# A change to a kernel

A Trainium2 kernel in Tile. Each change is traced through the code before it is run; then its result is given, and at the end why.

## The inputs

From the reference program:

~~~python
D_MODEL = 1024
BATCH = 1
SEQ = 1024
DEPTH = 2
GRID_W = 64
CTX_LEN = 256
D_FF = 4 * D_MODEL
EPS = 1e-6
N_EVEN = (DEPTH + 1) // 2
N_ODD = DEPTH // 2
MLSTM_HEADS = 6
MLSTM_DH = 128
D_A = MLSTM_HEADS * MLSTM_DH
D_B = D_MODEL - D_A
FNET_GROUPS = 4
FNET_GC = D_B // FNET_GROUPS
MLSTM_CHUNK = 64
QK_CONV_W = 3
EVEN_IN = 4 * D_A + 4 * MLSTM_HEADS + D_B
DIFF_HEADS = 6
DIFF_DH = 64
DIFF_DV = 2 * DIFF_DH
D_C = DIFF_HEADS * DIFF_DV
D_D = D_MODEL - D_C
CONV_W = 31
ODD_IN = 3 * D_C + 2 * D_D
Q_BLOCK = 128
ROPE_BASE = 10000.0
kernel_name = "hybrid_mlstm_fnet_diffattn_conformer_dit"
_first_inputs = setup_inputs
_narrow_inputs = setup_inputs
~~~

The reference program's inputs, by name, type and shape:

~~~text
x: float32 [1, 1024, 1024]
c: float32 [1, 1024]
ctx: float32 [1, 256, 1024]
c_ctx: float32 [1024]
w_mod: float32 [2, 1024, 6144]
b_mod: float32 [2, 6144]
g_norm: float32 [2, 2, 1024]
w_in_even: float32 [1, 1024, 3352]
b_gate: float32 [1, 24]
w_qk_conv: float32 [1, 3, 1536]
g_mlstm_head: float32 [1, 768]
w_out_even: float32 [1, 1024, 1024]
w_in_odd: float32 [1, 1024, 2816]
lam_p: float32 [1, 4, 64]
g_subln: float32 [1, 128]
w_dw: float32 [1, 31, 256]
g_conv_ln: float32 [1, 256]
b_conv_ln: float32 [1, 256]
w_out_odd: float32 [1, 1024, 1024]
w_ff1: float32 [2, 1024, 4096]
w_ff2: float32 [2, 4096, 1024]
g_final: float32 [1024]
~~~

## The kernel

This version passes the check below. Parts that the changes do not touch are left out, as marked.

~~~python
import math
from contextlib import ExitStack, nullcontext
import numpy as np
import concourse.bass as bass
from concourse import mybir
from concourse.masks import make_identity
F32 = mybir.dt.float32
F32R = mybir.dt.float32r
AF = mybir.ActivationFunctionType
ALU = mybir.AluOpType
PSUM = bass.MemoryType.PSUM
DRAM = bass.MemoryType.DRAM
ADD, SUB, MUL, MAX, MIN = ALU.add, ALU.subtract, ALU.mult, ALU.max, ALU.min
P = 128
D = 1024
KT = D // P
T_LAT, T_CTX = 1024, 256
NTOK = T_LAT + T_CTX
NCH = NTOK // P
EPS = 1e-6
TBS = [(0, 512), (512, 512), (1024, 256)]
HB = 3
V_C, V_CC, V_GN, V_BM, V_CONV, V_GH, V_GS, V_DW, V_LNG, V_LNB, V_GF = (
    0, 8, 16, 48, 144, 180, 186, 187, 249, 251, 253)
NVEC = 261
def body(tc, A, out):
    with ExitStack() as es:
        trunk(tc, es, A, out)
def flat(t):
    return t.rearrange("p a b c -> p (a b c)")
def trunk(tc, es, A, out):
    nc = tc.nc
    act, dve, pool, pe, sp = nc.scalar, nc.vector, nc.gpsimd, nc.tensor, nc.sync
    cst = es.enter_context(tc.tile_pool(name="cst", bufs=1))
    wp = es.enter_context(tc.tile_pool(name="wp", bufs=1))
    ap_ = es.enter_context(tc.tile_pool(name="acts", bufs=1))
    psa = es.enter_context(tc.tile_pool(name="psa", bufs=3, space=PSUM))
    psb_stack = es.enter_context(ExitStack())
    cur = {"psb": psb_stack.enter_context(tc.tile_pool(name="psb", bufs=4, space=PSUM))}
    dram = es.enter_context(tc.tile_pool(name="dram", bufs=1, space=DRAM))
    def f(ap):
        return ap.bitcast(F32)
    ident = cst.tile([P, P], F32, name="ident")
    make_identity(nc, ident)
    ones = cst.tile([P, P], F32, name="ones")
    nc.any.memset(ones, 1.0)
    oneD = cst.tile([P, 1], F32, name="oneD")
    nc.any.memset(oneD, 1.0 / D)
    vec = cst.tile([P, NVEC], F32, name="vec")
    sp.dma_start(vec, A["vec"])
    def col(i):
        return vec[:, i:i + 1]
    def acc(w=512):
        t = psa.tile([P, 512], F32, tag="acc", name="acc")
        return t[:, :w]
    def aux(name="aux"):
        return cur["psb"].tile([P, 512], F32, tag="aux", name=name)
    def lone():
        return cur["psb"].tile([P, 512], F32, tag="lone", bufs=1, name="lone")
    def wstage(src, shape):
        st = wp.tile([P, 1024], F32, tag="st", bufs=3, name="st")
        n = int(np.prod(shape))
        v = st[:, :n]
        if len(shape) == 2:
            v = v.rearrange("p (a b) -> p a b", b=shape[1])
        sp.dma_start(v, src)
        return v
    nsplit = [0]
    def wsplit(v, shape, pl=None, tag="wa", bufs=3):
        pl = pl or wp
        n = int(np.prod(shape))
        hi = pl.tile([P, 1024], F32R, tag=tag + "h", bufs=bufs, name=tag + "h")[:, :n]
        lo = pl.tile([P, 1024], F32R, tag=tag + "l", bufs=bufs, name=tag + "l")[:, :n]
        if len(shape) == 2:
            hi = hi.rearrange("p (a b) -> p a b", b=shape[1])
            lo = lo.rearrange("p (a b) -> p a b", b=shape[1])
        act.copy(hi, v)
        dve.tensor_sub(lo, v, f(hi))
        return hi, lo
    def wload(src, shape, pl=None, tag="wa", bufs=3):
        return wsplit(wstage(src, shape), shape, pl, tag, bufs)
    def actpair(tb, pl=None, pre="a", bufs=(32, 16)):
        pl = pl or ap_
        w = TBS[tb][1]
        t, b = (pre + "5", bufs[0]) if w == 512 else (pre + "2", bufs[1])
        hi = pl.tile([P, w], F32R, tag=t, bufs=b, name=t)
        lo = pl.tile([P, w], F32R, tag=t, bufs=b, name=t)
        return hi, lo
    def mm3(ps, lhs, rhs, first, last):
        (lh, ll), (rh, rl) = lhs, rhs
        pe.matmul(ps, lh, rh, start=first, stop=False)
        pe.matmul(ps, lh, rl, start=False, stop=False)
        pe.matmul(ps, ll, rh, start=False, stop=last)
    def proj(ps, w, h, order=range(KT)):
        for n, k in enumerate(order):
            mm3(ps, (w[0][:, k, :], w[1][:, k, :]), h[k], n == 0, n == KT - 1)
    sT = cst.tile([P, KT, 32], F32, name="sT")
    nc.any.memset(sT, 0.0)
    th = cst.tile([P, 16], F32, name="th")
    act.activation(th, vec[:, V_C:V_C + 16], AF.Tanh, scale=0.5)
    cs_ = cst.tile([P, 16], F32, name="cs_")
    dve.scalar_tensor_tensor(cs_, th, 1.0, vec[:, V_C:V_C + 16], ADD, MUL)
    dve.tensor_scalar(sT[:, :, 0], cs_[:, 0:8], 0.5, None, MUL)
    dve.tensor_scalar(sT[:, :, 1], cs_[:, 8:16], 0.5, None, MUL)
    mod = cst.tile([P, 2, 6, 8, 2], F32, name="mod")
    def mod_steps(l, ch, st_fn, nt=8):
        ps = lone()
        for t0 in range(0, 8, nt):
            for k in range(KT):
                st = st_fn(A["w_mod"][l, k, :, ch, t0 * P:(t0 + nt) * P])
                v = st.rearrange("p (t j i) -> p t j i", j=4, i=32)
                for j in range(4):
                    pe.matmul(ps[32 * j:32 * j + 32, t0 * 32:(t0 + nt) * 32], sT[:, k, :], v[:, :, j, :],
                              start=(k == 0), stop=(k == KT - 1), tile_position=(0, 32 * j))
                if k < KT - 1 or t0 + nt < 8:
                    yield
        mt = cst.tile([P, 256], F32, tag="mt", bufs=1, name="mt")
        dve.transpose(mt, ps[:, 0:256])
        b = vec[:, V_BM + (l * 6 + ch) * 8:V_BM + (l * 6 + ch) * 8 + 8]
        for s in range(2):
            dve.tensor_add(mod[:, l, ch, :, s], mt[:, s:256:32], b)
        yield
    def mod_chunk(l, ch, st_fn):
        for _ in mod_steps(l, ch, st_fn):
            pass
    AB = cst.tile([P, 4, 8, 2], F32, name="AB")
    def mod_affine(l, n):
        g = vec[:, V_GN + (2 * l + n) * 8:V_GN + (2 * l + n) * 8 + 8]
        for s in range(2):
            dve.scalar_tensor_tensor(AB[:, 2 * l + n, :, s], mod[:, l, 3 * n + 1, :, s], 1.0, g, ADD, MUL)
    def sq_acc(tmp, x, k, tot):
        w = x.shape[-1]
        if k == 0:
            act.activation(tot[:, :w], x, AF.Square)
        else:
            s = tmp()
            act.activation(s[:, :w], x, AF.Square)
            dve.tensor_add(tot[:, :w], tot[:, :w], s[:, :w])
    nhalf = cst.tile([P, 4], F32, name="nhalf")
    nc.any.memset(nhalf, -0.5)
    def rstd_of(tot, w, scale_col, aux=aux):
        n = w // P
        pr = aux()
        for j in range(n):
            pe.matmul(pr[:, j:j + 1], tot[:, j * P:(j + 1) * P], scale_col, start=True, stop=True)
        r4 = cst.tile([P, 4], F32, tag="r4", bufs=2, name="r4")
        dve.tensor_scalar(r4[:, :n], pr[:, :n], EPS, None, ADD)
        q4 = cst.tile([P, 4], F32, tag="q4", bufs=2, name="q4")
        pool.tensor_tensor(q4[:, :n], r4[:, :n], nhalf[:, :n], ALU.pow)
        dg = cst.tile([P, 4, P], F32, tag="dg", bufs=1, name="dg")
        for j in range(n):
            dve.tensor_scalar(dg[:, j, :], ident, q4[:, j:j + 1], None, MUL)
        pe.matmul(pr[:, :w], ones, dg[:, :n, :], start=True, stop=True)
        return pr
    def norm_apply(tmp, x, r, l, n, k, s, tb):
        w = x.shape[-1]
        t = tmp()[:, :w]
        b = mod[:, l, 3 * n, k, s:s + 1]
        dve.scalar_tensor_tensor(t, x, AB[:, 2 * l + n, k, s:s + 1], r[:, :w], MUL, MUL)
        hi, lo = actpair(tb)
        act.activation(hi, t, AF.Identity, bias=b)
        dve.scalar_tensor_tensor(lo, t, b, f(hi), ADD, SUB)
        return hi, lo
    hT = {}
    with tc.tile_pool(name="start", bufs=1) as p0, tc.tile_pool(name="startw", bufs=1) as p0w:
        xs = {(k, tb): p0.tile([P, TBS[tb][1]], F32, name=f"x{k}_{tb}") for tb in (0, 1, 2) for k in range(KT)}
        def tmp():
            return p0.tile([P, 512], F32, tag="tmp", bufs=8, name="tmp")
        def st0(src):
            t = p0w.tile([P, 1024], F32, tag="wm", bufs=6, name="wm")
            sp.dma_start(t, src)
            return t
        def load_xs(tb):
            o, w = TBS[tb]
            for k in range(KT):
                sp.dma_start(xs[k, tb], A["xT"][:, k, o:o + w])
# ... lines 177 to 181 left out
        load_xs(2)
        mod_affine(0, 0)
        for tb in (0, 1, 2):
            o, w = TBS[tb]
            tot = p0.tile([P, 512], F32, tag="tot", bufs=2, name="tot")
            for k in range(KT):
                sq_acc(tmp, xs[k, tb], k, tot)
            r = rstd_of(tot, w, oneD)
            for k in range(KT):
                hT[k, tb] = norm_apply(tmp, xs[k, tb], r, 0, 0, k, 1 if tb == 2 else 0, tb)
    rb = dram.tile([3, NCH, 2, 2, 2, P], F32, name="rb")
    dc = dram.tile([12, NCH], F32, name="dc")
    hraw = dram.tile([6, P, NTOK], F32, name="hraw")
    og = dram.tile([6, P, NTOK], F32, name="og")
    yf = dram.tile([2, P, NTOK], F32, name="yf")
    csw = cst.tile([P, 3, NCH, 12], F32, name="csw")
    decb = cst.tile([P, 12, NCH], F32, name="decb")
    cwh = cst.tile([P, 36], F32, name="cwh")
    dve.tensor_scalar(cwh, vec[:, V_CONV:V_CONV + 36], 0.5, None, MUL)
    ghh = cst.tile([P, 6], F32, name="ghh")
    dve.tensor_scalar(ghh, vec[:, V_GH:V_GH + 6], 0.5, None, MUL)
    def tok(c):
        tb, off = (c // 4, c % 4 * P) if c < 8 else (2, (c - 8) * P)
        return tb, off
    QS = P ** -0.5
    with ExitStack() as em, ExitStack() as eg:
        pm = em.enter_context(tc.tile_pool(name="mixa", bufs=1, reuse_waits="tile"))
        pf4 = eg.enter_context(tc.tile_pool(name="four", bufs=1, side="right", reuse_waits="tile"))
        pg = eg.enter_context(tc.tile_pool(name="gate", bufs=1, reuse_waits="tile"))
        G = pf4.tile([P, NCH, 24], F32, name="G")
        chd = pg.tile([P, 2, P], F32, name="chd")
        sp.dma_start(chd, A["chd"])
        bg = pf4.tile([P, 24], F32, name="bg")
        sp.dma_start(bg, A["b_gate"].partition_broadcast(P))
        fh = pf4.tile([P, NCH, 256], F32R, name="fh")
        fl = pf4.tile([P, NCH, 256], F32R, name="fl")
# ... lines 218 to 228 left out
        LI = pg.tile([P, NCH, 64], F32, name="LI")
        LF = pg.tile([P, NCH, 64], F32, name="LF")
# ... lines 231 to 236 left out
        def g12(name):
            return pg.tile([P, NCH, 2, 6], F32, name=name)
# ... lines 239 to 252 left out
        def rows(name):
            return pg.tile([64, NTOK], F32, name=name)
        RI, RF, M, F_ = rows("RI"), rows("RF"), rows("M"), rows("F_")
        for src, dst in ((LI, RI), (LF, RF)):
# ... lines 257 to 262 left out
        def rv(t, a, b):
            return t[32:64, b - 1::-1] if a == 0 else t[32:64, b - 1:a - 1:-1]
        def scan(o, d0, d1, init, op0, op1):
            dve.tensor_tensor_scan(o, d0, d1, init, op0, op1)
# ... lines 267 to 274 left out
        mn, mp, fl_, dcy = (pg.tile([64, NCH], F32, name=n) for n in ("mn", "mp", "fl_", "dcy"))
# ... lines 276 to 286 left out
        dve.tensor_sub(fl_, fl_, mn)
        def ch(t):
            return t.rearrange("p (c t) -> p c t", t=P)
        def columns(q, src):
            for c0 in (0, 8):
                n = min(8, NCH - c0)
                ps = aux("pst")
                for c in range(c0, c0 + n):
                    pe.transpose(ps[:, (c - c0) * 64:(c - c0 + 1) * 64], src[:, c * P:(c + 1) * P],
                                 ident[0:64, 0:64])
                v = ps[:, :n * 64].rearrange("p (c d x) -> p c d x", d=2, x=32)
                dve.tensor_copy(csw[:, q, c0:c0 + n, :].rearrange("p c (d x) -> p c d x", d=2),
                                v[:, :, :, 0:6])
        def to_rb(kind, t):
            for d in range(2):
                for g in range(3):
                    a = 32 * d + 2 * g
                    sp.dma_start(rb[g, :, kind, d].rearrange("c h t -> h c t"), ch(t)[a:a + 2])
# ... lines 305 to 313 left out
        for q, src in ((2, M), (0, RI), (1, RF)):
# ... lines 315 to 318 left out
        def qk_tile(dst, h, hh, wcol):
            w = wload(A["w_qk0"][wcol], (KT, P))
            u = pm.tile([P, NTOK + 4], F32, tag="u", bufs=1, name="u")
# ... lines 322 to 328 left out
            for tb, (o, n) in enumerate(TBS):
                b = o if tb < 2 else o + 2
                y = pm.tile([P, 512], F32, tag="cy", bufs=2, name="cy")[:, :n]
                t = pm.tile([P, 512], F32, tag="ct", bufs=2, name="ct")[:, :n]
# ... lines 333 to 338 left out
        def qk_proj(g, which):
            t = {}
            for tb, (o, n) in enumerate(TBS):
                tg, b = ("qk5", 6) if n == 512 else ("qk2", 3)
                t[tb] = pm.tile([P, 2, n], F32, tag=tg, bufs=b, name=tg)
            for hh in range(2):
                qk_tile(t, 2 * g + hh, hh, 6 * which + 2 * g + hh)
            return t
        k0 = qk_proj(0, 1)
# ... lines 348 to 355 left out
        def chan(zs, W, o0):
            n = W // 2
            for m in range(2):
                z0, y1 = (pm.tile([P, 512], F32, tag="ct", bufs=2, name="ct") for _ in range(2))
                z1, y0 = (pm.tile([P, 512], F32, tag="cy", bufs=2, name="cy") for _ in range(2))
# ... lines 361 to 382 left out
        pb = em.enter_context(tc.tile_pool(name="mixb", bufs=1, reuse_waits="tile"))
        def v_proj0(g):
            v = {}
            wv = [wload(A["w_v0"][g][:, a:a + 4, :], (4, 256)) for a in (0, 4)]
            for c in (9, 8, 7, 6, 5, 4, 3, 2, 1, 0):
                tb, off = tok(c)
                ps = acc(256)
                for kk in range(KT):
                    w = wv[kk // 4]
                    mm3(ps, tuple(t[:, off:off + P] for t in hT[kk, tb]),
                        (w[0][:, kk % 4, :], w[1][:, kk % 4, :]), kk == 0, kk == KT - 1)
                v[c] = pb.tile([P, 2, P + 1], F32, tag="v", bufs=13, name="v")
                nc.any.memset(v[c][:, :, P:P + 1], 1.0)
                act.copy(v[c][:, :, 0:P], ps.rearrange("p (h d) -> p h d", d=P))
            return v
        def pv3(t):
            return t[:, 0:2 * (P + 1)].rearrange("p (h d) -> p h d", d=P + 1)
        def stm(src):
            t = pb.tile([P, 512], F32, tag="stm", bufs=2, name="stm")
            sp.dma_start(t, src)
            return t
        def all_mods():
            for l, c in [(0, 2), (0, 4), (0, 3), (0, 5)] + [(1, c) for c in (1, 0, 2, 4, 3, 5)]:
                yield from mod_steps(l, c, stm, 4)
        mods = all_mods()
        def mods_on(n):
            for _ in range(n):
                next(mods, None)
        def st_update(g, c, d, k, v, old):
            tb, off = tok(c)
            pk = aux("pk")
            kw = pb.tile([P, 2, P], F32, tag="kw", bufs=2, name="kw")
            for hh in range(2):
                pe.transpose(pk[:, hh * P:(hh + 1) * P], k[tb][:, hh, off:off + P], ident)
            for hh in range(2):
                j = 6 * d + 2 * g + hh
                act.activation(kw[:, hh, :], pk[:, hh * P:(hh + 1) * P], AF.Copy, scale=csw[:, 1, c, j:j + 1])
            pu = aux("pu")
            for hh in range(2):
                pe.matmul(pv3(pu)[:, hh, :], kw[:, hh, :], v[c][:, hh, :], start=True, stop=True)
            new = pb.tile([P, 2, P + 1], F32, tag="c" + "fb"[d], bufs=(3, 10)[d], name="c" + "fb"[d])
            if old is None:
                act.copy(new, pv3(pu))
            else:
                for hh in range(2):
                    j = 6 * d + 2 * g + hh
                    dve.scalar_tensor_tensor(new[:, hh, :], old[:, hh, :], decb[:, j, c:c + 1], pv3(pu)[:, hh, :],
                                             MUL, ADD)
            return new
        def mlstm(g, q, k, v):
# ... lines 433 to 441 left out
            for c in order_f:
                tb, off = tok(c)
                bc = pb.tile([P, 2, 2, 2, P], F32, tag="bc", bufs=2, name="bc")
                sp.dma_start(bc, rb[g, c].partition_broadcast(P))
                E = pb.tile([P, 2, 2, P], F32, tag="E", bufs=2, name="E")
# ... lines 447 to 458 left out
                qs = pb.tile([P, 2, 2, P], F32, tag="qs", bufs=2, name="qs")
# ... lines 460 to 475 left out
                dd = pb.tile([P, 2, 2], F32, tag="dd", bufs=2, name="dd")
# ... lines 477 to 480 left out
                ht = pb.tile([P, 2, P], F32, tag="ht", bufs=2, name="ht")
                jk = pb.tile([P, P], F32, tag="jk", bufs=1, name="jk")
                ss = pb.tile([P, 2], F32, tag="ss", bufs=2, name="ss")
# ... lines 484 to 489 left out
                rs = pb.tile([P, 2], F32, tag="rs", bufs=2, name="rs")
                pool.tensor_tensor(rs, ss, nhalf[:, 0:2], ALU.pow)
                ph = aux("ph")
                ho = pb.tile([P, 2, P], F32, tag="ho", bufs=2, name="ho")
# ... lines 494 to 500 left out
        def o_tile(w, h, tb):
            o, n = TBS[tb]
            ps = acc(n)
            proj(ps, w, [hT[k, tb] for k in range(KT)])
            t = pm.tile([P, 512], F32, tag="ct", bufs=2, name="ct")[:, :n]
            act.activation(t, ps, AF.Tanh, scale=0.5)
            sp.dma_start(og[h, :, o:o + n], t)
        qk = (q0, k0)
        for g in range(3):
            v = v_proj0(g)
            mlstm(g, *qk, v)
            if g < 2:
                k0 = qk_proj(g + 1, 1)
                qk = (qk_proj(g + 1, 0), k0)
        mods_on(160)
        mod_affine(0, 1)
        mod_affine(1, 0)
        mod_affine(1, 1)
        for h in range(3):
            w = wload(A["w_o0"][h], (KT, P))
            for tb in (0, 1, 2):
                o_tile(w, h, tb)
        wo = [wload(A["w_o0"][h], (KT, P)) for h in (3, 4, 5)]
        for tb in (0, 1, 2):
            for h in (3, 4, 5):
                o_tile(wo[h - 3], h, tb)
    def strm(tb):
        return 1 if tb == 2 else 0
    class Res:
        def __init__(self, l, tmp):
            self.l, self.tmp, self.x, self.tot, self.bank = l, tmp, {}, {}, lone
        def update(self, ps, ch, fo, tb, norm, seg=None):
            xt, s = self.x[fo, tb], strm(tb)
            if seg:
                xt = xt[:, seg[1]:seg[1] + seg[2]]
            with tc.high_priority():
                dve.scalar_tensor_tensor(xt, ps, mod[:, self.l, ch, fo, s:s + 1], xt, MUL, ADD)
            if norm:
                key = seg or tb
                if fo == 0:
                    self.tot[key] = self.tmp()
                with tc.high_priority() if seg else nullcontext():
                    sq_acc(self.tmp, xt, fo, self.tot[key])
        def out_mm(self, w, cat, fo, tb, order):
            ps = acc(TBS[tb][1])
            proj(ps, w, [cat[k, tb] for k in range(KT)], order)
            self.update(ps, 2, fo, tb, True)
        def norm2(self, tb):
            r = rstd_of(self.tot[tb], TBS[tb][1], oneD, self.bank)
            return lambda: {(k, tb): norm_apply(self.tmp, self.x[k, tb], r, self.l, 1, k, strm(tb), tb) for k in range(KT)}
    def mlp(res, pf, pw, p2, tbs, h2, segs, finish, pre, lead):
        l = res.l
        nh = A["ff1"].shape[1]
        first = nh % HB or HB
        blocks = [list(range(first))] + [list(range(b, b + HB)) for b in range(first, nh, HB)]
        def load(hd, w1, w2):
            if hd not in w1:
                w1[hd] = wload(A["ff1"][l, hd], (KT, P))
            if hd not in w2:
                w2[hd] = wload(A["ff2"][l, hd], (1024,), pw, "wb")
        def up(w1, tb):
            n = TBS[tb][1]
            ps = acc(n)
            proj(ps, w1, [h2[k, tb] for k in range(KT)])
            r = pf.tile([P, 512], F32, tag="s5", bufs=13, name="s5")[:, :n]
            act.activation(r, ps, AF.Relu)
            act.activation(r, r, AF.Square)
            hi, lo = actpair(tb, p2 if tb == 2 else pf, "s", (13, 6))
            act.copy(hi, r)
            dve.tensor_sub(lo, r, f(hi))
            return hi, lo
        def down(blk, w2, s, fo, seg, norm):
            tb, a, n = seg
            ps = aux("ff2")[:, :n]
            for j, hd in enumerate(blk):
                mm3(ps, tuple(t[:, fo * P:(fo + 1) * P] for t in w2[hd]), tuple(t[:, a:a + n] for t in s[hd, tb]),
                    j == 0, j == len(blk) - 1)
            res.update(ps, 5, fo, tb, norm, seg if norm else None)
        def ups(blk, w1, w2, s, tb):
            for hd in blk:
                load(hd, w1, w2)
                s[hd, tb] = up(w1[hd], tb)
        torder = list(dict.fromkeys(g[0] for g in segs))
        w1, w2, s = {}, {}, {}
        for i, tb in enumerate(torder):
            for bi, blk in enumerate(blocks[:lead]):
                if lead > 1:
                    w1, w2, s = {}, {}, {}
                ups(blk, w1, w2, s, tb)
                if bi == 0 and i + 1 < len(torder):
                    pre[torder[i + 1]]()
                for fo in range(KT):
                    down(blk, w2, s, fo, (tb, 0, TBS[tb][1]), False)
        for blk in blocks[lead:-1]:
            w1, w2, s = {}, {}, {}
            for hd in blk:
                load(hd, w1, w2)
                for tb in tbs:
                    s[hd, tb] = up(w1[hd], tb)
            for fo in range(KT):
                for tb in tbs:
                    down(blk, w2, s, fo, (tb, 0, TBS[tb][1]), False)
        blk, late = blocks[-1], []
        w1, w2, s = {}, {}, {}
        two = len(torder) == 2
        ups(blk, w1, w2, s, torder[0])
        for i, tb in enumerate(torder):
            if i + 1 < len(torder):
                ups(blk[:1] if two else blk, w1, w2, s, torder[i + 1])
            elif two:
                ups(blk[1:], w1, w2, s, tb)
            for fn in late:
                fn()
            late = []
            for seg in segs:
                if seg[0] == tb:
                    for fo in range(KT):
                        down(blk, w2, s, fo, seg, True)
                        if fo == 3:
# ... lines 620 to 625 left out
    def split_act(t, tb):
        hi, lo = actpair(tb)
        act.copy(hi, t)
        dve.tensor_sub(lo, t, f(hi))
        return hi, lo
    def cat0(k, tb):
        o, w = TBS[tb]
        st = wp.tile([P, 1024], F32, tag="st", bufs=3, name="st")
        a = st[:, :w]
        if k < 6:
            b = st[:, 512:512 + w]
            sp.dma_start(a, hraw[k, :, o:o + w])
            sp.dma_start(b, og[k, :, o:o + w])
            dve.scalar_tensor_tensor(a, b, 1.0, a, ADD, MUL)
        else:
            sp.dma_start(a, yf[k - 6, :, o:o + w])
        return split_act(a, tb)
    xd = dram.tile([P, KT, T_LAT], F32, name="xd")
    h1 = {}
    with ExitStack() as ef:
        pfw, pfx, pf, pfy = (ef.enter_context(tc.tile_pool(name=n, bufs=1, reuse_waits="tile"))
                             for n in ("ffw0", "ffx0", "ff0", "ffy0"))
        def tmp():
            return pf.tile([P, 512], F32, tag="s5", bufs=13, name="s5")
        res = Res(0, tmp)
        cat = {}
        order = (6, 7, 0, 1, 2, 3, 4, 5)
        ws = [wload(A["w_out0"][fo], (KT, P)) for fo in range(2)]
        for tb in (0, 1, 2):
            for k in order:
                cat[k, tb] = cat0(k, tb)
        for tb in (0, 1, 2):
            o, w = TBS[tb]
            for k in range(KT):
                tg, b = ("x5", 8) if tb < 2 else ("x2", 4)
                res.x[k, tb] = (pfx if tb == 1 or tb == 2 and k < 4 else pfy).tile([P, w], F32, tag=tg, bufs=b, name=tg)
        for fo in range(5):
            w = ws[fo] if fo < 2 else wload(A["w_out0"][fo], (KT, P))
            for tb in (0, 1, 2):
                o, n = TBS[tb]
# ... lines 666 to 669 left out
        h2, late = {}, {}
        for tb in (0, 2, 1):
            for fo in range(5, 8):
                res.out_mm(wl[fo - 5], cat, fo, tb, order)
            if tb == 2:
                h2.update(late[0]())
            late[tb] = res.norm2(tb)
        pre = {tb: lambda tb=tb: h2.update(late[tb]()) for tb in (1, 2)}
        def fin0(seg, r):
            tb, o, w = seg[0], *TBS[seg[0]]
            def apply():
                for k in range(KT):
                    if tb < 2:
                        sp.dma_start(xd[:, k, o:o + w], res.x[k, tb])
                    h1[k, tb] = norm_apply(tmp, res.x[k, tb], r, 1, 0, k, strm(tb), tb)
            return apply
        mlp(res, pf, pfw, pfy, (0, 1, 2), h2, [(tb, 0, TBS[tb][1]) for tb in (0, 2, 1)], fin0, pre, 1)
    lam_init = 0.8 - 0.6 * math.exp(-0.3 * 1)
    ha = dram.tile([6, P, T_LAT], F32, name="ha")
    yd = dram.tile([2, P, T_LAT], F32, name="yd")
    qd = dram.tile([3, 4, 2, 2, 32, T_LAT], F32R, name="qd")
    kd = dram.tile([3, 4, 2, 2, 32, NTOK], F32R, name="kd")
    e1, er = ExitStack(), ExitStack()
    pv = e1.enter_context(tc.tile_pool(name="val1", bufs=1, reuse_waits="tile"))
    pm = e1.enter_context(tc.tile_pool(name="mix1", bufs=1, reuse_waits="tile"))
    pc = er.enter_context(tc.tile_pool(name="proj1", bufs=1, side="right", reuse_waits="tile"))
    psb_stack.close()
    psb2 = e1.enter_context(tc.tile_pool(name="psb2", bufs=2, space=PSUM, reuse_waits="tile"))
    cur["psb"] = psb2
    pss = e1.enter_context(tc.tile_pool(name="pss", bufs=3, space=PSUM, reuse_waits="tile"))
    dwh = pv.tile([P, 62], F32, name="dwh")
    dve.tensor_scalar(dwh, vec[:, V_DW:V_DW + 62], 0.5, None, MUL)
    lnh = pv.tile([P, 4], F32, name="lnh")
    dve.tensor_scalar(lnh, vec[:, V_LNG:V_LNG + 4], 0.5, None, MUL)
    gsl = pv.tile([P, 1], F32, name="gsl")
    dve.tensor_scalar(gsl, col(V_GS), 1.0 - lam_init, None, MUL)
    one256 = pv.tile([P, P], F32, name="one256")
    nc.any.memset(one256, 1.0 / 256)
    lp = pv.tile([P, 4, 64], F32, name="lp")
    sp.dma_start(lp, A["lam_p"].partition_broadcast(P))
    lq = pv.tile([P, 2, 64], F32, name="lq")
    dve.tensor_mul(lq[:, 0, :], lp[:, 0, :], lp[:, 1, :])
    dve.tensor_mul(lq[:, 1, :], lp[:, 2, :], lp[:, 3, :])
    ls = pv.tile([P, 2], F32, name="ls")
    dve.tensor_reduce(ls, lq, mybir.AxisListType.X, ADD)
    act.activation(ls, ls, AF.Exp)
    nlam = pv.tile([P, 1], F32, name="nlam")
    dve.tensor_sub(nlam, ls[:, 1:2], ls[:, 0:1])
    dve.tensor_scalar(nlam, nlam, -lam_init, None, ADD)
    def hk(tb):
        return [h1[k, tb] for k in range(KT)]
    z = []
    def glu(m):
        wg = wload(A["w_glu"][2 + m], (KT, P))
        wa = wload(A["w_glu"][m], (KT, P))
        u = pc.tile([P, T_LAT + 30], F32, tag="uz", bufs=3, name="uz")
        nc.any.memset(u[:, 0:15], 0.0)
        nc.any.memset(u[:, T_LAT + 15:], 0.0)
        for tb in (0, 1):
            o = TBS[tb][0]
            pg_, pa_ = acc(), acc()
            proj(pg_, wg, hk(tb))
            t = pc.tile([P, 512], F32, tag="rt", bufs=3, name="rt")
            act.activation(t, pg_, AF.Tanh, scale=0.5)
            proj(pa_, wa, hk(tb))
            dve.scalar_tensor_tensor(u[:, 15 + o:15 + o + 512], t, 1.0, pa_, ADD, MUL)
        return u
    def conv(m, u):
        zm = pc.tile([P, T_LAT + 30], F32, tag="uz", bufs=3, name="uz")[:, 0:T_LAT]
        dve.tensor_scalar(zm, u[:, 0:T_LAT], dwh[:, m:m + 1], None, MUL)
        for j in range(1, 31):
            dve.scalar_tensor_tensor(zm, u[:, j:j + T_LAT], dwh[:, 2 * j + m:2 * j + m + 1], zm, MUL, ADD)
        z.append(zm)
    def layernorm_silu():
        for tb in (0, 1):
            o = TBS[tb][0]
            pmn = acc()
            for m in range(2):
                pe.matmul(pmn, one256, z[m][:, o:o + 512], start=(m == 0), stop=(m == 1))
            zt = pc.tile([P, 512], F32, tag="rt", bufs=3, name="rt")
            tq = pc.tile([P, 512], F32, tag="rt", bufs=3, name="rt")
            for m in range(2):
                dve.tensor_sub(z[m][:, o:o + 512], z[m][:, o:o + 512], pmn)
                act.activation(tq if m else zt, z[m][:, o:o + 512], AF.Square)
            dve.tensor_add(zt, zt, tq)
            r = rstd_of(zt, 512, one256[:, 0:1], acc)
            for m in range(2):
                v = z[m][:, o:o + 512]
                dve.tensor_mul(v, v, r)
                act.activation(v, v, AF.Identity, scale=lnh[:, m:m + 1], bias=lnh[:, 2 + m:3 + m])
                t = pc.tile([P, 512], F32, tag="rt", bufs=3, name="rt")
                act.activation(t, v, AF.Tanh)
                dve.scalar_tensor_tensor(v, t, 1.0, v, ADD, MUL)
                sp.dma_start(yd[m, :, o:o + 512], v)
    def to_stack(dst, g, half, t, o, n, sc):
        hi = pc.tile([P, 512], F32R, tag="rh", bufs=2, name="rh")[:, :n]
        lo = pc.tile([P, 512], F32R, tag="rh", bufs=2, name="rh")[:, :n]
        act.activation(hi, t, AF.Copy, scale=sc)
        dve.scalar_tensor_tensor(lo, t, sc, f(hi), MUL, SUB)
        for kind, s in ((0, hi), (1, lo)):
            sp.dma_start(f(dst[g, :, kind, half, :, o:o + n]), f(s))
    def rope_proj(g, q):
        w = [wload(A["w_qk1"][q, g, half], (KT, P)) for half in range(2)]
        dst, sc = (kd, 1.0) if q else (qd, 0.125)
        for tb in ((0, 1, 2) if q else (0, 1)):
            o, n = TBS[tb]
            pA, pB = acc(n), acc(n)
            proj(pA, w[0], hk(tb))
            proj(pB, w[1], hk(tb))
            t = [pc.tile([P, 512], F32, tag="rt", bufs=3, name="rt")[:, :n] for _ in range(3 if tb < 2 else 2)]
            if tb == 2:
                act.copy(t[0], pA)
                act.copy(t[1], pB)
                to_stack(dst, g, 0, t[0], o, n, sc)
                to_stack(dst, g, 1, t[1], o, n, sc)
                continue
            c_, s_ = (pc.tile([P, 512], F32, tag=x, bufs=1, name=x) for x in ("rc", "rs"))
            sp.dma_start(c_, A["rope"][0, :, o:o + n])
            sp.dma_start(s_, A["rope"][1, :, o:o + n])
            dve.tensor_mul(t[0], pA, c_)
            dve.tensor_mul(t[1], pB, s_)
            dve.tensor_sub(t[2], t[0], t[1])
            dve.tensor_mul(t[0], pA, s_)
            dve.tensor_mul(t[1], pB, c_)
            to_stack(dst, g, 0, t[2], o, n, sc)
            dve.tensor_add(t[0], t[0], t[1])
            to_stack(dst, g, 1, t[0], o, n, sc)
    def v_proj(g):
        wv = [wload(A["w_v1"][g][:, a:a + 4, :], (4, 256)) for a in (0, 4)]
        v = {}
        for c in (0, 1, 2, 3, 8, 9, 4, 5, 6, 7):
            tb, off = tok(c)
            ps = acc(256)
            for kk in range(KT):
                w = wv[kk // 4]
                mm3(ps, tuple(t[:, off:off + P] for t in h1[kk, tb]),
                    (w[0][:, kk % 4, :], w[1][:, kk % 4, :]), kk == 0, kk == KT - 1)
            vt = pv.tile([P, 256], F32, tag="v", bufs=13, name="v")
            act.copy(vt, ps)
            v[c] = vt
        return v
    SEG = ((0, 512), (512, 512), (1024, 256))
    AX = mybir.AxisListType.X
    def attention(g, v, tb_major):
        K, Q = {}, {}
        its = [(0, 0), (1, 0), (1, 1), (0, 1)] if tb_major else [(hh, tb) for hh in (0, 1) for tb in (0, 1)]
        for hh, tb in its:
            o = TBS[tb][0]
            for m in range(2):
                if (hh, m) not in K:
                    K.pop((1 - hh, m), None)
                    K[hh, m] = pm.tile([P, NTOK], F32R, tag="K", bufs=3, name="K")
                    sp.dma_start(f(K[hh, m]), f(kd[g, 2 * hh + m].rearrange("a b i t -> (a b i) t")))
                Q[m] = pm.tile([P, 2, 512], F32R, tag="Q", bufs=3, name="Q")
                for kind in range(2):
                    src = qd[g, 2 * hh + m, kind].rearrange("b i t -> (b i) t")[:, o:o + 512]
                    for dup in range(2):
                        sp.dma_start(f(Q[m][64 * dup:64 * dup + 64, kind, :]), f(src))
            for qb in range(4):
                p = []
                Z = pt.tile([P, 2, 3], F32, tag="Z", bufs=3, name="Z")
                for m in range(2):
                    S, mx = [], pt.tile([P, 3], F32, tag="mx", bufs=3, name="mx")
                    for i, (a, n) in enumerate(SEG):
                        s_ = acc(n) if tb_major and tb == 0 and m else pss.tile([P, 512], F32, tag="S", name="S")[:, :n]
                        for kind in range(2):
                            pe.matmul(s_, Q[m][:, kind, qb * P:(qb + 1) * P], K[hh, m][:, a:a + n],
                                      start=(kind == 0), stop=(kind == 1))
                        dve.tensor_reduce(mx[:, i:i + 1], s_, AX, MAX)
                        S.append(s_)
                    nm = pt.tile([P, 1], F32, tag="nm", bufs=3, name="nm")
                    dve.tensor_reduce(nm, mx, AX, MAX, negate=True)
                    e = pt.tile([P, NTOK], F32, tag=f"p{m}", bufs=2, name=f"p{m}")
                    for i, (a, n) in enumerate(SEG):
                        act.activation(e[:, a:a + n], S[i], AF.Exp, bias=nm, accum_out=Z[:, m, i:i + 1])
                    p.append(e)
                zs = pt.tile([P, 4], F32, tag="zs", bufs=3, name="zs")
                dve.tensor_reduce(zs[:, 0:2], Z, AX, ADD)
                dve.reciprocal(zs[:, 2:4], zs[:, 0:2])
                c1 = pt.tile([P, 1], F32, tag="c1", bufs=2, name="c1")
# ... lines 850 to 852 left out
                for c0 in (0, 4, 8):
# ... lines 854 to 857 left out
                    aT = pt.tile([P, 512], F32, tag="aT", bufs=3, name="aT")
                    act.copy(aT[:, :n * P], pT[:, :n * P])
                    po = aux("po") if po is None else po
                    for c in range(c0, c0 + n):
                        pe.matmul(po[:, 0:P], aT[:, (c - c0) * P:(c - c0 + 1) * P], v[c][:, hh * P:(hh + 1) * P],
                                  start=(c == 0), stop=(c == NCH - 1))
                ob = pt.tile([P, P], F32, tag="ob", bufs=2, name="ob")
                ss = pt.tile([P, 2], F32, tag="ss", bufs=2, name="ss")
# ... lines 866 to 869 left out
                act.activation(ob, po[:, 0:P], AF.Copy, scale=ss[:, 1:2])
                pe.transpose(po[:, P:2 * P], ob, ident)
                oo = pt.tile([P, P], F32, tag="oo", bufs=2, name="oo")
                act.activation(oo, po[:, P:2 * P], AF.Copy, scale=gsl)
                t0 = o + qb * P
                sp.dma_start(ha[2 * g + hh, :, t0:t0 + P], oo)
    pt = e1.enter_context(tc.tile_pool(name="att", bufs=1, reuse_waits="tile"))
    def qk_proj1(g):
        rope_proj(g, 1)
        rope_proj(g, 0)
    v = v_proj(0)
    u = [glu(0)]
    qk_proj1(0)
    conv(0, u[0])
    attention(0, v, False)
    u.append(glu(1))
    qk_proj1(1)
    v = v_proj(1)
    conv(1, u[1])
    attention(1, v, False)
    layernorm_silu()
    qk_proj1(2)
    v = v_proj(2)
    er.close()
    attention(2, v, True)
    def cat1(k, tb):
        o, w = TBS[tb]
        a = wp.tile([P, 1024], F32, tag="st", bufs=3, name="st")[:, :w]
        sp.dma_start(a, (ha[k] if k < 6 else yd[k - 6])[:, o:o + w])
        return split_act(a, tb)
    px = es.enter_context(tc.tile_pool(name="x0", bufs=1, side="right", reuse_waits="tile"))
    order = (6, 7, 0, 1, 2, 3, 4, 5)
    res = Res(1, lambda: px.tile([P, 512], F32, tag="t", bufs=5, name="t"))
    cat, h2 = {}, {}
    def load_x(pl, tb):
        o, w = TBS[tb]
        for k in range(KT):
            res.x[k, tb] = pl.tile([P, w], F32, tag="x", bufs=8, name="x")
            sp.dma_start(res.x[k, tb], xd[:, k, o:o + w])
    def out_rows(tb):
        for k in order:
            cat[k, tb] = cat1(k, tb)
        for fo in range(KT):
            res.out_mm(wload(A["w_out1"][fo], (KT, P)), cat, fo, tb, order)
        h2.update(res.norm2(tb)())
    res.bank = aux
    load_x(px, 0)
    out_rows(0)
    e1.close()
    psb3 = es.enter_context(tc.tile_pool(name="psb3", bufs=4, space=PSUM, reuse_waits="tile"))
    cur["psb"] = psb3
    res.bank = lone
    pfw, pfx, pf = (es.enter_context(tc.tile_pool(name=n, bufs=1, reuse_waits="tile")) for n in ("ffw1", "ffx1", "ff1"))
    load_x(pfx, 1)
    def fin1(seg, r):
        tb, a, n = seg
        o = TBS[tb][0] + a
        def apply():
            for k in range(KT):
                t = res.x[k, tb][:, a:a + n]
                dve.scalar_tensor_tensor(t, t, col(V_GF + k), r[:, :n], MUL, MUL)
                sp.dma_start(out[:, k, o:o + n], t)
        return apply
    mlp(res, pf, pfw, None, (0, 1), h2, [(0, 0, 512), (1, 0, 256), (1, 256, 256)], fin1, {1: lambda: out_rows(1)}, 2)
def fourier_tables():
    def pos(T):
        t, k = np.arange(T)[:, None], np.arange(T // 2)[None, :]
        ang = 2 * np.pi * ((t * k) % T) / T
        c, s = np.cos(ang), np.sin(ang)
        s[:, 0] = 1.0 - 2.0 * (np.arange(T) % 2)
        return (np.concatenate([c, s], axis=1) / np.sqrt(T)).astype(np.float32)
    j = np.arange(64)
    ang = 2 * np.pi * (np.outer(j, j) % 64) / 64
    chd = np.zeros((P, 2, P), np.float32)
    for q, m in enumerate((np.cos(ang), np.sin(ang))):
        chd[0:64, q, 0:64] = chd[64:, q, 64:] = (m / 8.0).astype(np.float32)
    return pos(T_LAT).reshape(8, P, 1024), pos(T_CTX).reshape(2, P, 256).transpose(1, 0, 2), chd
def rope_tables():
    t = np.arange(T_LAT)
    inv = np.float32(10000.0) ** (-np.arange(16, dtype=np.float32) / np.float32(16))
    ang = np.concatenate([(t // 64).astype(np.float32)[:, None] * inv, (t % 64).astype(np.float32)[:, None] * inv], 1)
    ang = np.tile(ang.T, (4, 1))
    return np.stack([np.cos(ang), np.sin(ang)]).astype(np.float32)
def layout(inputs):
# ... lines 954 to 957 left out
    cols = [i["c"][0], i["c_ctx"], i["g_norm"], i["b_mod"], i["w_qk_conv"][0], i["g_mlstm_head"][0],
            i["g_subln"][0], i["w_dw"][0], i["g_conv_ln"][0], i["b_conv_ln"][0], i["g_final"]]
    a["vec"] = np.concatenate([v.reshape(-1, P) for v in cols], axis=0).T
    we = i["w_in_even"][0]
    def cols128(w):
        return w.reshape(KT, P, -1, P).transpose(2, 1, 0, 3)
    a["w_qk0"] = cols128(we[:, 0:1536])
    a["w_v0"] = we[:, 1536:2304].reshape(KT, P, 3, 256).transpose(2, 1, 0, 3)
    a["w_o0"] = cols128(we[:, 2304:3072])
    a["w_gf"] = we[:, 3072:3352].reshape(KT, P, 280).transpose(1, 0, 2)
    a["b_gate"] = i["b_gate"][0]
    a["tabl"], a["tabc"], a["chd"] = fourier_tables()
    a["w_out0"], a["w_out1"] = cols128(i["w_out_even"][0]), cols128(i["w_out_odd"][0])
    wo = i["w_in_odd"][0]
    a["w_glu"] = cols128(wo[:, 2304:2816])
    a["w_v1"] = wo[:, 1536:2304].reshape(KT, P, 3, 256).transpose(2, 1, 0, 3)
    a["w_qk1"] = wo[:, 0:1536].reshape(KT, P, 2, 3, 4, 2, 32).transpose(2, 3, 5, 1, 0, 4, 6)
    a["lam_p"] = i["lam_p"][0]
    a["rope"] = rope_tables()
    a["ff1"] = np.stack([cols128(i["w_ff1"][l]) for l in range(2)])
    a["ff2"] = i["w_ff2"].reshape(2, -1, P, D)
    a["w_mod"] = i["w_mod"].reshape(2, KT, P, 6, D)
    return {k: np.ascontiguousarray(v) for k, v in a.items()}
def kernel(**inputs):
    import concourse.bacc as bacc
    import concourse.tile as tile
    from concourse.bass_utils import run_bass_kernel_spmd
    nc = bacc.Bacc("TRN2", target_bir_lowering=False, num_devices=1, dynamic_dma_scratch_size=1024)
    arrays, A = {}, {}
    for n, v in layout(inputs).items():
        arrays[f"in_{n}_dram"] = v
        A[n] = nc.dram_tensor(f"in_{n}_dram", v.shape, mybir.dt.from_np(v.dtype), kind="ExternalInput").ap()
    out = nc.dram_tensor("out_0_dram", (P, KT, T_LAT), F32, kind="ExternalOutput").ap()
# ... lines 991 to 996 left out
~~~

## The check

Each version is built for the chip and then run in the instruction-level simulator with its race detector on. The run must end, and the outputs must be finite and agree with the reference within bounds. A version can fail by a data race, a semaphore race, a deadlock, NaN or inf, wrong values, a read of memory that it has not written, or a refusal by the build. The simulator fills memory that was never written with NaN and refuses most reads of bytes that still belong to an earlier tile. Tile gives a tile its slot at its first write; tiles of one tag take their slots in the order in which the code first writes them, while other ready work may be reordered; a deadlock over slots is found when the kernel is built. The race detector takes semaphore waits and drains, with what follows from them, as order. Queue order serves between TensorE's matmuls and transposes, except in the row-tile case below; on another engine it does not order a compute instruction's write after an earlier compute instruction's read, whatever the distance. It also counts as data races, when nothing orders them, two engines on one PSUM bank and 32-partition quadrant, reads included; two matmuls from different row tiles of one tiling mode into one bank and quadrant; and two Pool instructions in which different Q7 cores both read or both write the same 16 partitions, the cores being counted from each operand's start partition. A wait on an engine's compute instruction covers its earlier compute instructions. Most reads of SBUF or PSUM bytes last written under another tensor's name are refused, padding included.

## Change 1, to the kernel above

~~~diff
--- before.py
+++ after.py
@@ -20,6 +20,7 @@
 EPS = 1e-6
 TBS = [(0, 512), (512, 512), (1024, 256)]
 HB = 3
+OUT1 = (6, 7, 0, 1, 2, 3, 4, 5)
 V_C, V_CC, V_GN, V_BM, V_CONV, V_GH, V_GS, V_DW, V_LNG, V_LNB, V_GF = (
     0, 8, 16, 48, 144, 180, 186, 187, 249, 251, 253)
 NVEC = 261
@@ -79,12 +80,14 @@
         return hi, lo
     def wload(src, shape, pl=None, tag="wa", bufs=3):
         return wsplit(wstage(src, shape), shape, pl, tag, bufs)
-    def actpair(tb, pl=None, pre="a", bufs=(32, 16)):
+    def actpair(tb, pl=None, pre="a", bufs=(32, 8)):
         pl = pl or ap_
-        w = TBS[tb][1]
-        t, b = (pre + "5", bufs[0]) if w == 512 else (pre + "2", bufs[1])
-        hi = pl.tile([P, w], F32R, tag=t, bufs=b, name=t)
-        lo = pl.tile([P, w], F32R, tag=t, bufs=b, name=t)
+        if tb == 2:
+            t = pl.tile([P, 512], F32R, tag=pre + "2", bufs=bufs[1], name=pre + "2")
+            return t[:, :256], t[:, 256:]
+        t = pre + "5"
+        hi = pl.tile([P, 512], F32R, tag=t, bufs=bufs[0], name=t)
+        lo = pl.tile([P, 512], F32R, tag=t, bufs=bufs[0], name=t)
         return hi, lo
     def mm3(ps, lhs, rhs, first, last):
         (lh, ll), (rh, rl) = lhs, rhs
@@ -123,10 +126,37 @@
     def mod_chunk(l, ch, st_fn):
         for _ in mod_steps(l, ch, st_fn):
             pass
+    one1 = cst.tile([P, 33], F32, name="one1")
+    nc.any.memset(one1, 0.0)
+    nc.any.memset(one1[:, 1:2], 1.0)
+    def mod_steps_dve(l, ch, ns, eng, load, nk, accs):
+        b0 = V_BM + (l * 6 + ch) * 8
+        for q in range(4):
+            av = accs()
+            for k0 in range(0, KT, nk):
+                w = load(A["w_mod"][l, k0:k0 + nk, :, ch, q * 256:(q + 1) * 256].rearrange("k p c -> p k c"), (nk, 256))
+                for k in range(k0, k0 + nk):
+                    for s in range(ns):
+                        if k == 0:
+                            eng.tensor_scalar(av[s], w[:, 0, :], sT[:, 0, s:s + 1], None, MUL)
+                        else:
+                            eng.scalar_tensor_tensor(av[s], w[:, k - k0, :], sT[:, k, s:s + 1], av[s], MUL, ADD)
+                    yield
+            ps = lone()
+            for s in range(ns):
+                v = av[s].rearrange("p (t j i) -> p t j i", j=4, i=32)
+                for j in range(4):
+                    pe.matmul(ps[32 * j:32 * j + 32, 0:64], one1[:, 1 - s:33 - s], v[:, :, j, :], start=(s == 0),
+                              stop=(s == ns - 1), tile_position=(0, 32 * j))
+            mt = cst.tile([P, 4, P], F32, tag="dg", name="mq")[:, 0, 0:64]
+            dve.transpose(mt, ps[:, 0:64])
+            for s in range(ns):
+                dve.tensor_add(mod[:, l, ch, 2 * q:2 * q + 2, s], mt[:, s:64:32], vec[:, b0 + 2 * q:b0 + 2 * q + 2])
+            yield
     AB = cst.tile([P, 4, 8, 2], F32, name="AB")
-    def mod_affine(l, n):
+    def mod_affine(l, n, ns=2):
         g = vec[:, V_GN + (2 * l + n) * 8:V_GN + (2 * l + n) * 8 + 8]
-        for s in range(2):
+        for s in range(ns):
             dve.scalar_tensor_tensor(AB[:, 2 * l + n, :, s], mod[:, l, 3 * n + 1, :, s], 1.0, g, ADD, MUL)
     def sq_acc(tmp, x, k, tot):
         w = x.shape[-1]
@@ -194,7 +224,7 @@
     hraw = dram.tile([6, P, NTOK], F32, name="hraw")
     og = dram.tile([6, P, NTOK], F32, name="og")
     yf = dram.tile([2, P, NTOK], F32, name="yf")
-    csw = cst.tile([P, 3, NCH, 12], F32, name="csw")
+    csw = cst.tile([P, 3 * NCH * 12], F32, tag="csw", name="csw").rearrange("p (a b c) -> p a b c", b=NCH, c=12)
     decb = cst.tile([P, 12, NCH], F32, name="decb")
     cwh = cst.tile([P, 36], F32, name="cwh")
     dve.tensor_scalar(cwh, vec[:, V_CONV:V_CONV + 36], 0.5, None, MUL)
@@ -397,17 +427,20 @@
             return v
         def pv3(t):
             return t[:, 0:2 * (P + 1)].rearrange("p (h d) -> p h d", d=P + 1)
-        def stm(src):
-            t = pb.tile([P, 512], F32, tag="stm", bufs=2, name="stm")
+        def stm(src, shape):
+            t = pb.tile([P, 1, 256], F32, tag="stm", bufs=3, name="stm")
             sp.dma_start(t, src)
             return t
+        def avm():
+            return [cst.tile([P, 256], F32, tag="mt", name="av0"), pb.tile([P, 256], F32, tag="av1", bufs=1, name="av1")]
         def all_mods():
-            for l, c in [(0, 2), (0, 4), (0, 3), (0, 5)] + [(1, c) for c in (1, 0, 2, 4, 3, 5)]:
-                yield from mod_steps(l, c, stm, 4)
+            for l, c in ((0, 2), (0, 4), (0, 3), (0, 5)):
+                yield from mod_steps_dve(l, c, 2, dve, stm, 1, avm)
         mods = all_mods()
         def mods_on(n):
-            for _ in range(n):
-                next(mods, None)
+            with tc.high_priority(offset=-400):
+                for _ in range(n):
+                    next(mods, None)
         def st_update(g, c, d, k, v, old):
             tb, off = tok(c)
             pk = aux("pk")
@@ -514,8 +547,6 @@
                 qk = (qk_proj(g + 1, 0), k0)
         mods_on(160)
         mod_affine(0, 1)
-        mod_affine(1, 0)
-        mod_affine(1, 1)
         for h in range(3):
             w = wload(A["w_o0"][h], (KT, P))
             for tb in (0, 1, 2):
@@ -548,7 +579,7 @@
         def norm2(self, tb):
             r = rstd_of(self.tot[tb], TBS[tb][1], oneD, self.bank)
             return lambda: {(k, tb): norm_apply(self.tmp, self.x[k, tb], r, self.l, 1, k, strm(tb), tb) for k in range(KT)}
-    def mlp(res, pf, pw, p2, tbs, h2, segs, finish, pre, lead):
+    def mlp(res, pf, pw, p2, tbs, h2, segs, finish, pre, lead, side):
         l = res.l
         nh = A["ff1"].shape[1]
         first = nh % HB or HB
@@ -565,7 +596,7 @@
             r = pf.tile([P, 512], F32, tag="s5", bufs=13, name="s5")[:, :n]
             act.activation(r, ps, AF.Relu)
             act.activation(r, r, AF.Square)
-            hi, lo = actpair(tb, p2 if tb == 2 else pf, "s", (13, 6))
+            hi, lo = actpair(tb, p2 if tb == 2 else pf, "s", (13, 3))
             act.copy(hi, r)
             dve.tensor_sub(lo, r, f(hi))
             return hi, lo
@@ -598,8 +629,12 @@
                 for tb in tbs:
                     s[hd, tb] = up(w1[hd], tb)
             for fo in range(KT):
+                for _ in range(3):
+                    next(side, None)
                 for tb in tbs:
                     down(blk, w2, s, fo, (tb, 0, TBS[tb][1]), False)
+        for _ in side:
+            pass
         blk, late = blocks[-1], []
         w1, w2, s = {}, {}, {}
         two = len(torder) == 2
@@ -683,7 +718,16 @@
                         sp.dma_start(xd[:, k, o:o + w], res.x[k, tb])
                     h1[k, tb] = norm_apply(tmp, res.x[k, tb], r, 1, 0, k, strm(tb), tb)
             return apply
-        mlp(res, pf, pfw, pfy, (0, 1, 2), h2, [(tb, 0, TBS[tb][1]) for tb in (0, 2, 1)], fin0, pre, 1)
+        def avs():
+            return [cst.tile([P, 360], F32, tag="csw", name="av0")[:, 0:256],
+                    cst.tile([P, 256], F32, tag="mt", name="av1")]
+        def mods1():
+            for c in (1, 0, 2, 4, 3, 5):
+                yield from mod_steps_dve(1, c, 2 if c < 2 else 1, dve, wstage, 4, avs)
+            mod_affine(1, 0)
+            mod_affine(1, 1, 1)
+        mlp(res, pf, pfw, pfy, (0, 1, 2), h2, [(tb, 0, TBS[tb][1]) for tb in (0, 2, 1)], fin0, pre, 1,
+            mods1())
     lam_init = 0.8 - 0.6 * math.exp(-0.3 * 1)
     ha = dram.tile([6, P, T_LAT], F32, name="ha")
     yd = dram.tile([2, P, T_LAT], F32, name="yd")
@@ -831,7 +875,7 @@
                 for m in range(2):
                     S, mx = [], pt.tile([P, 3], F32, tag="mx", bufs=3, name="mx")
                     for i, (a, n) in enumerate(SEG):
-                        s_ = acc(n) if tb_major and tb == 0 and m else pss.tile([P, 512], F32, tag="S", name="S")[:, :n]
+                        s_ = pss.tile([P, 512], F32, tag="S", name="S")[:, :n]
                         for kind in range(2):
                             pe.matmul(s_, Q[m][:, kind, qb * P:(qb + 1) * P], K[hh, m][:, a:a + n],
                                       start=(kind == 0), stop=(kind == 1))
@@ -873,6 +917,7 @@
                 act.activation(oo, po[:, P:2 * P], AF.Copy, scale=gsl)
                 t0 = o + qb * P
                 sp.dma_start(ha[2 * g + hh, :, t0:t0 + P], oo)
+                yield
     pt = e1.enter_context(tc.tile_pool(name="att", bufs=1, reuse_waits="tile"))
     def qk_proj1(g):
         rope_proj(g, 1)
@@ -881,46 +926,69 @@
     u = [glu(0)]
     qk_proj1(0)
     conv(0, u[0])
-    attention(0, v, False)
+    for _ in attention(0, v, False):
+        pass
     u.append(glu(1))
     qk_proj1(1)
     v = v_proj(1)
     conv(1, u[1])
-    attention(1, v, False)
+    for _ in attention(1, v, False):
+        pass
     layernorm_silu()
     qk_proj1(2)
     v = v_proj(2)
     er.close()
-    attention(2, v, True)
     def cat1(k, tb):
         o, w = TBS[tb]
         a = wp.tile([P, 1024], F32, tag="st", bufs=3, name="st")[:, :w]
         sp.dma_start(a, (ha[k] if k < 6 else yd[k - 6])[:, o:o + w])
         return split_act(a, tb)
     px = es.enter_context(tc.tile_pool(name="x0", bufs=1, side="right", reuse_waits="tile"))
-    order = (6, 7, 0, 1, 2, 3, 4, 5)
     res = Res(1, lambda: px.tile([P, 512], F32, tag="t", bufs=5, name="t"))
     cat, h2 = {}, {}
-    def load_x(pl, tb):
+    def load_x(pl, tb, t, dt):
         o, w = TBS[tb]
         for k in range(KT):
-            res.x[k, tb] = pl.tile([P, w], F32, tag="x", bufs=8, name="x")
+            res.x[k, tb] = f(pl.tile([P, w], dt, tag=t, bufs=8, name=t))
             sp.dma_start(res.x[k, tb], xd[:, k, o:o + w])
-    def out_rows(tb):
-        for k in order:
+    def out_part(fo, tb, a, b):
+        w = wload(A["w_out1"][fo][:, a:b, :], (b - a, P))
+        ps = acc(TBS[tb][1])
+        for j in range(a, b):
+            mm3(ps, (w[0][:, j - a, :], w[1][:, j - a, :]), cat[OUT1[j], tb], j == a, j == b - 1)
+        res.update(ps, 2, fo, tb, b == KT)
+    def load_cat(tb, ks):
+        for k in ks:
             cat[k, tb] = cat1(k, tb)
+    res.bank = acc
+    load_x(px, 0, "x", F32)
+    load_cat(0, OUT1[:6])
+    for n, _ in enumerate(attention(2, v, True)):
+        if n < 8:
+            out_part(n, 0, 0, 6)
+        elif n < 11:
+            out_part(n - 8, 1, 0, 6)
+        elif n < 15:
+            for fo in (2 * n - 22, 2 * n - 21):
+                out_part(fo, 0, 6, KT)
+        if n == 3:
+            load_cat(1, OUT1[:6])
+            load_x(ap_, 1, "a2", F32R)
+        elif n == 10:
+            load_cat(0, OUT1[6:])
+    h2.update(res.norm2(0)())
+    for fo in range(3, KT):
+        out_part(fo, 1, 0, 6)
+    def rows1():
+        load_cat(1, OUT1[6:])
         for fo in range(KT):
-            res.out_mm(wload(A["w_out1"][fo], (KT, P)), cat, fo, tb, order)
-        h2.update(res.norm2(tb)())
-    res.bank = aux
-    load_x(px, 0)
-    out_rows(0)
+            out_part(fo, 1, 6, KT)
+        h2.update(res.norm2(1)())
     e1.close()
     psb3 = es.enter_context(tc.tile_pool(name="psb3", bufs=4, space=PSUM, reuse_waits="tile"))
     cur["psb"] = psb3
     res.bank = lone
-    pfw, pfx, pf = (es.enter_context(tc.tile_pool(name=n, bufs=1, reuse_waits="tile")) for n in ("ffw1", "ffx1", "ff1"))
-    load_x(pfx, 1)
+    pfw, pf = (es.enter_context(tc.tile_pool(name=n, bufs=1, reuse_waits="tile")) for n in ("ffw1", "ff1"))
     def fin1(seg, r):
         tb, a, n = seg
         o = TBS[tb][0] + a
@@ -930,7 +998,7 @@
                 dve.scalar_tensor_tensor(t, t, col(V_GF + k), r[:, :n], MUL, MUL)
                 sp.dma_start(out[:, k, o:o + n], t)
         return apply
-    mlp(res, pf, pfw, None, (0, 1), h2, [(0, 0, 512), (1, 0, 256), (1, 256, 256)], fin1, {1: lambda: out_rows(1)}, 2)
+    mlp(res, pf, pfw, None, (0, 1), h2, [(0, 0, 512), (1, 0, 256), (1, 256, 256)], fin1, {1: rows1}, 2, iter(()))
 def fourier_tables():
     def pos(T):
         t, k = np.arange(T)[:, None], np.arange(T // 2)[None, :]
@@ -967,7 +1035,8 @@
     a["w_gf"] = we[:, 3072:3352].reshape(KT, P, 280).transpose(1, 0, 2)
     a["b_gate"] = i["b_gate"][0]
     a["tabl"], a["tabc"], a["chd"] = fourier_tables()
-    a["w_out0"], a["w_out1"] = cols128(i["w_out_even"][0]), cols128(i["w_out_odd"][0])
+    a["w_out0"] = cols128(i["w_out_even"][0])
+    a["w_out1"] = cols128(i["w_out_odd"][0])[:, :, OUT1, :]
     wo = i["w_in_odd"][0]
     a["w_glu"] = cols128(wo[:, 2304:2816])
     a["w_v1"] = wo[:, 1536:2304].reshape(KT, P, 3, 256).transpose(2, 1, 0, 3)
~~~

### Trace

1. Hunks in order.
- `OUT1`: a module tuple.
- `actpair`: tb 2 takes one [P,512] tile of tag a2 (8 bufs) or s2 (3 bufs), cut in two halves.
- `one1` [P,33]; `mod_steps_dve` uses tags stm/st, mt, csw, av1, lone and dg; `mod_affine` gains `ns`.
- `csw` becomes a flat 360-element tile with a tag.
- `stm`, `avm`, `all_mods`, `mods_on` rewritten; the layer-1 affines leave the mixer.
- `mlp` gains `side`; `mods1` feeds it.
- `attention` yields, and S always comes from pss; `out_part` is interleaved; x for tb 1 moves into tag a2; `pfx` goes; `rows1` replaces `out_rows`.
- `w_out1` is permuted on the host.

2. Does the halved tile in `actpair` keep shapes and counts? `t[:, :256], t[:, 256:]` gives two [P,256] views, the width of tb 2. Before: 16 tiles of 1 KiB, 8 pairs. Now: 8 tiles of 2 KiB, 8 pairs. For s: 6 x 1 KiB against 3 x 2 KiB, three pairs for HB = 3. `up` slices nothing beyond 256. A cat0 tile for tb 2 waits for both halves of an hT pair; both are last read in `o_tile`, traced earlier. No hold-and-wait.

3. Is the column sum right? For s=0 lhsT is `one1[:, 1:33]`, whose column 0 is 1.0; for s=1 it is `one1[:, 0:32]`, whose column 1 is 1.0. So row 32j+s of the bank gets the sum over partitions of av[s], and the other rows add zero. With ns=2, start is at s=0 and stop at s=1, same 64 columns. The Trainium skill's PSUM page clears bits per bank and written quadrant, so the four column tiles do not disturb one another. All of them are row tile 0, so the row-tile conflict does not arise.

4. Transpose: ps[32j+m, 32t+i] goes to mt[32j+i, 32t+m]. `mt[:, s:64:32]` picks t=0,1, channel q*256+t*128+32j+i, into `mod[:, l, ch, 2q:2q+2, s]`. For q=3 that is tiles 6,7. The bias columns b0+2q match. All 128 rows and 64 columns of ps are written before the read.

5. Are the accumulators written before being read? At k==0 `tensor_scalar` writes av[s] in full. Layer 0, nk=1: w is [P,1,256], index k-k0 = 0. Layer 1, nk=4: `wstage(src, (4,256))` fills 1024 elements; k=4 reloads and uses index 0; k=7 index 3. The source `k p c -> p k c` matches both. All VectorE SBUF operands start at partition 0.

6. Shared tags. mt holds [P,256], as before. dg is [P,4,P], the shape of `rstd_of`. csw: av0 is [P,360], written and read only in 0:256, and its first write waits for csw's readers, all in the mixer. lone, one buffer: in layer 0 the `norm2(1)` result is read by `pre[1]`, which runs in the lead loop before the first `next(side)`. In the mixer no printed code but mods uses lone. Could a chain of waits close? av waits on matmuls, these on lone, lone on the transpose, the transpose on dg; each earlier holder is traced earlier and depends on nothing later.

7. Are all mods done in time? Layer 0: 4 chunks x 4 q x 9 yields = 144, and `mods_on(160)` exhausts that even with no call in mlstm. Layer 1: 6x4x9 = 216; nh=32, first=2, 11 blocks, 9 middle ones x 8 x 3 = 216 nexts; the remaining affines run in `for _ in side`, before the last block. `fin0` needs mod(1, 0 and 1) for both streams: ns is 2 for c<2. Chunks 2 to 5 are read only with s=0, since layer 1 after attention handles tb 0,1. `mod_affine(1, 1, 1)` agrees.

8. Space in the mixer, as the total is near the limit. cst about 9,792 bytes with one1 padded to 160; acts 81,920; wp 36,864; mixa 44,064; mixb 54,784 (v 13,728, cb 10,560, bc 8,192; stm 3x1,024 plus av1 1,024 equals the old 4,096). Total 227,424 against about 228,200. The growth is 160 bytes from one1, and about 770 remain among printed tiles. Layer-0 mlp: 217,088 + 9,792 = 226,880, which also fits.

9. Attention(2): is anything read before it is written? Its order gives n 0-3 hh0/tb0, 4-7 hh1/tb0, 8-11 hh1/tb1, 12-15 hh0/tb1. `load_cat(0, OUT1[:6])` reads yd and ha[0..3], from `layernorm_silu` and attentions 0 and 1. At n=3 the same for tb 1. At n=10 `OUT1[6:]` = 4,5 for tb 0: complete since n=7. tb 1 of 4,5 is loaded in `rows1`, after the generator ends.

10. The parts: n 0-7 do fo 0-7 on tb 0, j 0-5. n 8-10 do fo 0-2 on tb 1, with x and cat from n=3. n 11-14 do fo 2n-22, 2n-21 = 0..7, j 6,7. Afterwards fo 3..7 on tb 1, then rows1. Each (fo, tb) gets both halves once; x takes ps*mod twice, which sums the same product. norm is true only at b == KT, so squares see final x and tot is created at fo=0.

11. Weights: `[:, :, OUT1, :]` permutes axis 2, the KT axis, of (fo, P, KT, P), and `cat[OUT1[j], tb]` matches w index j-a. wload of (6,P) or (2,P) fits 1024.

12. Slots of a5 (16 pairs). cat 6 + 6 + 2 = 14, then h2 tb 0 needs 8: two free plus the six released tb-0 pairs. rows1 adds 2 (8+6+2 = 16). h2 tb 1 takes the 8 cat pairs once out_parts end. Would a strict rotation break, h2's pairs 24-31 landing on pairs 14,15? Allocation is from a free pool, and live pairs never exceed 16.

13. Slots of a2: 8 tiles of x for tb 1. The h1 tb-2 tiles are last read by `qk_proj1(2)` and `v_proj(2)`, traced earlier; later actpairs use tb 0,1 only. The DMA fills all 512 columns, `f()` is a same-size view, and no matmul reads x.

14. PSUM in attention: psa 3 + aux 2 + pss 3 = 8. `res.bank = acc` avoids lone in psb2. Three S tiles per m fit pss. After e1 closes: 3 + 4 + 1. rows1 calls norm2(1) with bank lone on psb3.

15. Staging st: the cat1 loads at n=10 wait for ha, whose producers need no st. No cycle. Parts of mlstm and layout are left out; the printed edits do not depend on their contents beyond `mods_on(n)`. `high_priority(offset=-400)` only alters priority.

16. Weighing: no fault was found. Riskiest is the reuse of csw/mt/lone/dg inside the mlp, closed by the bufs=1 waits and the 216-count with `for _ in side`. Next come the a5 slot budget and the thin mixer space. A pass is forecast.

Verdict before the run: it passes the check (chance of passing: 80 in 100).

### Result

The version passed the check.

## Why change 1 passed

A near version deadlocked:

~~~text
DeadlockException: Deadlock detected!
Tile s5_8528 (needed by I-8530, InstTensorTensor from kernel.py::596) is waiting for a slot of tag 's5' (without tag= or offset=, a tile's tag is its name) of pool 'ff0' (bufs=12); all of that tag's slots are held by s5_8279, s5_8280, s5_8311, s5_8312, s5_8387, s5_8388, s5_8419, s5_8420, s5_8495, s5_8496, s5_8524, s5_8527.
Tile ff2_8664 (needed by I-8665, InstMatmult from kernel.py::91) is waiting for a slot of tag 'aux' of pool 'psb' (bufs=4); all of that tag's slots are held by ff2_8584, ff2_8595, ff2_8625, ff2_8636.
[cut]
~~~

From that version to this one (the hunks that bear on the fault; 11 others are left out):

~~~diff
--- before.py
+++ after.py
@@ -589,8 +594,8 @@
             ps = acc(n)
             proj(ps, w1, [h2[k, tb] for k in range(KT)])
-            r = pf.tile([P, 512], F32, tag="s5", bufs=12, name="s5")[:, :n]
+            r = pf.tile([P, 512], F32, tag="s5", bufs=13, name="s5")[:, :n]
             act.activation(r, ps, AF.Relu)
             act.activation(r, r, AF.Square)
-            hi, lo = actpair(tb, p2 if tb == 2 else pf, "s", (12, 6))
+            hi, lo = actpair(tb, p2 if tb == 2 else pf, "s", (13, 3))
             act.copy(hi, r)
             dve.tensor_sub(lo, r, f(hi))
@@ -677,5 +682,5 @@
                              for n in ("ffw0", "ffx0", "ff0", "ffy0"))
         def tmp():
-            return pf.tile([P, 512], F32, tag="s5", bufs=12, name="s5")
+            return pf.tile([P, 512], F32, tag="s5", bufs=13, name="s5")
         res = Res(0, tmp)
         cat = {}
~~~

The tightest place is tag `s5` of pool `ff0` in the middle blocks of the layer-0 `mlp`. The loop `for tb in tbs: s[hd, tb] = up(w1[hd], tb)` keeps a hi and a lo tile for each of three `hd` at tb 0 and tb 1, last read by the later `down` calls. That is 12 tiles of `s5`; tb 2 uses `s2`. While the sixth pair is made, `r` is also an `s5` tile, and `dve.tensor_sub(lo, r, f(hi))` reads it in the instruction that first writes `lo`. The peak is 13. `bufs=13` on `r` and `tmp`, with `(13, 3)` in `actpair`, gives exactly that.

The near version had 12. Its message lists five pairs of adjacent numbers plus s5_8524 and s5_8527 as holders, likely `r` and hi of the sixth pair, with s5_8528, needed by an InstTensorTensor, waiting. `r` cannot be freed before the subtraction that needs the slot, and the pairs wait for `down`. The `aux` wait is likely a consequence; the report is cut. The slot rule comes from the check's text and the message. Packing tb 2 as `(13, 3)` leaves this count alone: three tiles hold three pairs. The kernel before the change also had 13.

On a chip. No chip run of this version is shown, and a pass in the simulator leaves that open.

The trace in hindsight. The forecast came from many closed checks rather than one decisive step. Step 2 came nearest to the real limit, counting `s2` as "three pairs for HB = 3", but no step counted `s5`, where 12 kept tiles plus `r` need all 13 slots. Step 16 therefore named the reuse of csw, mt, lone and dg as riskiest and left out the place that broke nearby. Recounts of 144 and 216 yields, 16 `a5` pairs, 8 PSUM banks and about 770 spare bytes among printed tiles agree with the code. The result settles the open doubts on slot cycles in steps 6, 12 and 15 and on space in step 8. Step 8 rested partly on left-out mixer lines, and step 7 did not need them.

To carry over. When a change repacks or resizes a tag shared by kept pairs and a scratch tile, count the kept tiles at the last producer plus the scratch that the same instruction still reads, and compare that with `bufs`.
